# A change to a kernel

A Trainium2 kernel in raw Bass. Each change is traced through the code before it is run; then its result is given, and at the end why.

## The inputs

From the reference program:

~~~python
D_MODEL = 1024
BATCH = 1
SEQ = 1024
DEPTH = 1
SSM_WIDTH = D_MODEL // 2
SSM_GROUP = 16
SSM_GROUPS = SSM_WIDTH // SSM_GROUP
SSM_STATE = 64
N_HEADS = 8
HEAD_DIM = 64
ATTN_WIDTH = N_HEADS * HEAD_DIM
KV_DIM = HEAD_DIM
IDX_HEADS = 4
IDX_DIM = 64
INDEX_TOPK = 256
Q_BLOCK = 128
N_BRANCH = 2
D_FF = -(-8 * D_MODEL // (3 * 256)) * 256
RMS_EPS = 1e-6
DT_MIN = 1e-3
DT_MAX = 1e-1
IN_SIZES = (SSM_WIDTH, ATTN_WIDTH, KV_DIM, KV_DIM, IDX_HEADS * IDX_DIM, IDX_DIM, IDX_HEADS, N_BRANCH * D_MODEL)
IN_COLS = sum(IN_SIZES)
IN_SPLITS = tuple(int(s) for s in np.cumsum(IN_SIZES)[:-1])
DEPTH_2 = 2
SSD_HEAD_DIM = 64
SSD_WIDTH = D_MODEL
SSD_HEADS = SSD_WIDTH // SSD_HEAD_DIM
SSD_GROUPS = 4
SSD_STATE = 128
SSD_CONV = 4
SSD_CHUNK = 128
SSD_CONV_CH = SSD_WIDTH + 2 * SSD_GROUPS * SSD_STATE
DA_QK_DIM = 64
DA_V_DIM = 128
DA_HEADS = D_MODEL // DA_V_DIM
DA_QK_WIDTH = DA_HEADS * 2 * DA_QK_DIM
DA_WIDTH = DA_HEADS * DA_V_DIM
REL_BUCKETS = 32
REL_MAX_DIST = 128
def setup_inputs(seed=0):
    out = dict(first_inputs(seed))
    for name, value in second_inputs(seed + 1).items():
        if name != "x":
            out[name + "_2"] = value
    return out
def setup_inputs(seed=0):
    import zlib
    import numpy as np
    out = dict(_drawn_inputs(seed))
    spreads = {}
    factors = {'norm1_g': 3.127,
     'A_re': 8.0,
     'B_re': 3.105,
     'B_im': 3.172,
     'C_re': 3.15,
     'C_im': 3.205,
     'b_glu': 8.0,
     'q_norm_g': 8.0,
     'k_norm_g': 8.0,
     'idx_k_norm_g': 6.019}
    for name, (base, spread) in spreads.items():
        noise = np.random.default_rng([zlib.crc32(name.encode()), seed]).standard_normal(out[name].shape)
        drawn = base * np.exp(spread * noise) if base else spread * noise
        out[name] = __import__('jax').numpy.asarray(drawn.astype(out[name].dtype))
    for name, factor in factors.items():
        out[name] = (out[name] * factor).astype(out[name].dtype)
    return out
~~~

## The kernel

This version passes the check below. Parts that the changes do not touch are left out, as marked.

~~~python
from contextlib import ExitStack
import numpy as np
import concourse.bass as bass
from concourse import mybir
from concourse.alu_op_type import AluOpType as ALU
F32 = mybir.dt.float32
F32R = mybir.dt.float32r
U32 = mybir.dt.uint32
ACT = mybir.ActivationFunctionType
AX = mybir.AxisListType
P = 128
L = 1024
D = 1024
# ... lines 14 to 17 left out
DMA = 16
HUGE = 1e30
class Place:
    left = []
    def __init__(self, nc, tag):
        self.nc, self.tag, self.ctx, self.signals, self.numbers = nc, tag, ExitStack(), ExitStack(), []
        self.cleared = []
    def __enter__(self):
        self.ctx.__enter__()
        return self
    def __exit__(self, *a):
        for place in self.cleared:
            place.signals.close()
        if self.numbers and a[0] is None:
            Place.left.append(self)
        return self.ctx.__exit__(*a)
    def close(self):
        self.__exit__(None, None, None)
    def clear_left(self, eng):
        numbers = sorted(n for place in Place.left for n in place.numbers)
        runs = []
        for n in numbers:
            if runs and runs[-1][1] == n:
                runs[-1][1] = n + 1
            else:
                runs.append([n, n + 1])
        for first, end in runs:
            eng.sem_clear(range(first, end))
        self.cleared, Place.left = self.cleared + Place.left, []
    def sb(self, name, shape, dt=F32, side="left"):
        return self.ctx.enter_context(self.nc.sbuf_tensor(f"{self.tag}_{name}", shape, dt, side=side))
    def ps(self, name, shape, dt=F32):
        return self.ctx.enter_context(self.nc.psum_tensor(f"{self.tag}_{name}", shape, dt))
    def sem(self, name):
        sem = self.signals.enter_context(self.nc.semaphore(f"{self.tag}_{name}"))
        self.numbers.append(sem.num)
        return sem
    def store_sem(self, name):
        return self.nc.alloc_semaphore(f"{self.tag}_{name}")
class Link:
    def __init__(self, eng, sem):
        self.eng, self.sem, self.base, self.n = eng, sem, 0, 0
# ... lines 60 to 106 left out
        self.raw = pl.sb("first_raw", [P, KD, cols])
# ... lines 108 to 116 left out
class FirstItems:
# ... lines 118 to 149 left out
    def close(self):
        self.place.close()
class FirstTiles:
# ... lines 153 to 177 left out
    def close(self):
        self.place.close()
# ... lines 180 to 205 left out
        self.raw = pl.sb("raw", [P, KD, 2 * P])
# ... lines 207 to 212 left out
        self.w_ld = [pl.sem(f"chunk_loaded{s}") for s in range(2)]
# ... lines 214 to 342 left out
S_GROUPS, S_CH, S_N = 32, 16, 64
S_J = S_GROUPS // 2
S_T = 8
S_C = L // S_T
S_W = S_GROUPS * S_CH
S_E, S_CP = 2 * S_J * S_C, 2 * S_J * (S_T + 1) * S_CH
# ... lines 349 to 354 left out
        self.wide = late.sb("s_wide", [P, S_CP], side="right")
        self.Wn = late.sb("s_Wn", [P, 2, S_J, S_T, S_CH], side="right")
        self.E = self.wide[:, 0:S_E].rearrange("p (a j c) -> p a j c", a=2, c=S_C)
        self.CP = self.wide[:, :].rearrange("p (a j k q) -> p a j k q", a=2, j=S_J, q=S_CH)
# ... lines 359 to 387 left out
def first_projection(nc, tag, XT, segments, pre, ss, kept):
# ... lines 389 to 395 left out
    at, PW, cB, CP, Wn, E = ss.at, ss.PW, ss.cB, ss.CP, ss.Wn, ss.E
# ... lines 397 to 399 left out
    with Place(nc, tag) as pl:
        raw = pre.raw
        ws = [pre.ws, pl.sb("ws", [P, 2, KD, NC], F32R)]
        stage = pl.sb("stage", [P, B, NC])
        acc = pl.ps("acc", [P, B, NC])
        w_ld = pl.sem("w_loaded")
# ... lines 406 to 593 left out
def reduce_blocks(nc, tag, AT, W, TW, res, out, g, begun, spare, long, short, turns=None, XT=None, pre=None, after=(), room=None):
# ... lines 595 to 616 left out
    with Place(nc, tag) as pl:
# ... lines 618 to 636 left out
        acc = pl.ps("acc", [P, 2, HT, NC])
# ... lines 638 to 695 left out
        with nc.Block(no_gpsimd_drain=True) as block:
# ... lines 697 to 815 left out
            def _(dve):
                def add(name, t):
                    b, late, right = INTO[name]
                    part = y[:, late * HT + t, right * NC:(right + 1) * NC]
# ... lines 820 to 919 left out
def reduce_tokens_seven(nc, tag, AT, W, res, out, g, begun, turns, X7, W_next):
# ... lines 921 to 925 left out
    with Place(nc, tag) as pl:
# ... lines 927 to 931 left out
        acc = pl.ps("acc", [P, HT, 2, NC])
# ... lines 933 to 972 left out
        with nc.Block(no_gpsimd_drain=True) as block:
# ... lines 974 to 1133 left out
            def _(pool):
# ... lines 1135 to 1138 left out
                for i in range(N):
# ... lines 1140 to 1150 left out
                    if p and 2 <= k < 6:
# ... lines 1152 to 1155 left out
                        X7.add(pool, X7.raw, k - 2).then_inc(pre_sum, 1)
# ... lines 1157 to 1159 left out
def swiglu_up(nc, tag, X7, Wg, Wu, hT, begun, outputs):
# ... lines 1161 to 1168 left out
    with Place(nc, tag) as pl:
        ws, w_ld, feature = X7.slots, X7.w_ld, X7.feature
        p1, u2, u3, gate0 = (pl.sb(n, [P, NC]) for n in ("p1", "u2", "u3", "gate0"))
# ... lines 1172 to 1177 left out
        acc = pl.ps("acc", [P, 2, 3, NC])
# ... lines 1179 to 1213 left out
        with nc.Block(no_gpsimd_drain=True) as block:
            @block.sync
            def _(sp):
# ... lines 1217 to 1228 left out
                for c in range(2, chunks):
                    sp.wait_ge(split, turn[at["P3", c - 2]])
                    for u, v in enumerate((Wgv, Wuv)):
                        sp.dma_start(X7.weights(c)[:, :, u * P:(u + 1) * P], v[:, :, c * P:(c + 1) * P]).then_inc(w_ld[c % 2], DMA)
# ... lines 1233 to 1277 left out
            def _(act):
                def round_operand(i):
# ... lines 1280 to 1285 left out
                    elif c:
                        act.wait_ge(w_ld[c % 2], (c + c % 2) // 2 * 2 * DMA)
# ... lines 1288 to 1297 left out
                def keep_first(c):
# ... lines 1299 to 1301 left out
                    act.activation(p1[:, :], acc[:, c % 2, 0, :], ACT.Copy).then_inc(p1_kept, 1)
# ... lines 1303 to 1338 left out
            def _(dve):
# ... lines 1340 to 1343 left out
                def sum_first(c):
# ... lines 1345 to 1347 left out
                    dve.tensor_tensor(gate0[:, :], acc[:, c % 2, 1, :], p1[:, :], ALU.add).then_inc(gate0_in, 1)
                def next_sums(c, some):
                    dve.wait_ge(split, turn[at["P3", c - 1]])
                    if some[0] == 0:
                        dve.wait_ge(w_ld[c % 2], (c + c % 2) // 2 * 2 * DMA)
# ... lines 1353 to 1422 left out
            def _(pool):
# ... lines 1424 to 1426 left out
                for c in range(chunks):
                    pool.wait_ge(h0, c + 1)
                    pool.dma_start(hT[c * P:(c + 1) * P, 0:NC], gate0[:, :]).then_inc(out_st[0], DMA)
                    pool.wait_ge(gate1_out, c + 1)
                    pool.tensor_tensor(up1[:, :], up1[:, :], gate1[:, :], ALU.mult).then_inc(h1, 1)
# ... lines 1432 to 1438 stand in the diff
        raw = pl.sb("raw", [P, 2, KS, D])
        w = pl.sb("w", [P, 2, 2, KS, D], F32R)
        y = pl.sb("y", [P, 2, 2, KS, L], F32R)
        g = pl.sb("g", [P, 2, 2, NC])
# ... lines 1443 to 1449 stand in the diff
        first = pl.sem("first_branch_summed")
        summed = pl.sem("group_summed")
# ... lines 1452 to 1454 left out
        src = [(t, x, b, k) for b in range(2) for k in range(KS) for t, x in (((ysT, yaT)[b], y), ((Ws, Wa)[b], w))]
        with nc.Block(no_gpsimd_drain=True) as block:
# ... lines 1457 to 1462 stand in the diff
                for i in range(G):
                    n, h, s = i // 2, i % 2, i % 2
                    if i >= 2:
                        sp.wait_ge(gated, i - 1)
                    for b in range(2):
                        sp.dma_start(g[:, s, b, :], gT[b * D + n * P:b * D + (n + 1) * P,
# ... lines 1469 to 1473 left out
            def _(pe):
# ... lines 1475 to 1478 left out
                for b in range(2):
                    for k in range(KS):
                        pe.wait_ge(split, 2 * (b * KS + k + 1))
# ... lines 1482 to 1493 left out
            def _(dve):
                for i, (_, t, b, k) in enumerate(src):
                    dve.wait_ge(rounded, i + 1)
                    dve.tensor_tensor(t[:, b, 1, k], raw[:, i % 2, k], t[:, b, 0, k].bitcast(F32), ALU.subtract).then_inc(split, 1)
                for i in range(G):
# ... lines 1499 to 1503 left out
                    dve.tensor_tensor(part[:, s, :, :], acc[:, i % 4, :, :], g[:, s, :, :], ALU.mult).then_inc(gated, 1)
# ... lines 1505 to 1507 left out
            def _(pool):
                pl.clear_left(pool)
                for i in range(G):
# ... lines 1511 to 1514 left out
                    pool.tensor_tensor(m[:, s, :], part[:, s, 0, :], part[:, s, 1, :], ALU.add).then_inc(merged, 1)
            @block.scalar
            def _(act):
                for i, (_, t, b, k) in enumerate(src):
                    act.wait_ge(raw_ld[i], DMA)
                    act.activation(t[:, b, 0, k], raw[:, i % 2, k], ACT.Copy).then_inc(rounded, 1)
                for i in range(G):
                    n, h, s = i // 2, i % 2, i % 2
                    act.wait_ge(merged, i + 1)
                    act.dma_start(mT[n * P:(n + 1) * P, h * NC:(h + 1) * NC], m[:, s, :]).then_inc(out_st[s], DMA)
# ... lines 1525 to 1528 left out
A_H, A_D = 8, 64
I_H = 4
# ... lines 1531 to 1536 left out
def sparse_prepare(nc, tag, p1, gains, F, V, wi, ident, ss, kept):
# ... lines 1538 to 1540 left out
    with Place(nc, tag) as pl:
# ... lines 1542 to 1548 left out
        acc = pl.ps("acc", [P, B, NC])
# ... lines 1550 to 1564 left out
        with nc.Block(no_gpsimd_drain=True) as block:
            @block.sync
            def _(sp):
                def rows(t):
                    if t >= 2:
                        sp.wait_ge(scaled, t - 1)
                    sp.dma_start(row[:, t % 2, :], p1[t * P:(t + 1) * P, Q0:Q0 + R]).then_inc(ld[t % 2], DMA)
                def store(i):
                    n, b = i // 2, i % B
                    sp.wait_ge(moved, i + 1)
                    if i % 2 == 0:
                        sp.dma_start(kept["WT"][:, n * NC:(n + 1) * NC], stage[:, b, :]).then_inc(out_st[b], DMA)
                    else:
                        g = 8 * (n // 2) + n % 2
                        sp.dma_start(kept["K"][:, g:g + 7:2, :], stage[0:S_CH, b, :].rearrange("p (g m) -> p g m", m=P)).then_inc(out_st[b], DMA)
# ... lines 1580 to 1596 left out
            def _(pool):
# ... lines 1598 to 1600 left out
                pool.memset(V[:, :, A_D:2 * A_D], 1.0).then_inc(ones, 1)
# ... lines 1602 to 1612 left out
            def _(act):
                def move(i):
# ... lines 1615 to 1620 left out
                    else:
                        act.activation(stage[0:S_CH, b, :], acc[0:S_CH, b, :], ACT.Copy).then_inc(moved, 1)
# ... lines 1623 to 1640 left out
            def _(dve):
                link = Link(dve, chain)
                for t in range(TT):
# ... lines 1644 to 1663 left out
                    dve.tensor_tensor(F[:, :, t * P:(t + 1) * P], pT[:, s, :, :],
                                      gc[:, :].unsqueeze(2).to_broadcast([P, 8, P]), ALU.mult).then_inc(stored, 1)
# ... lines 1666 to 1690 left out
SEARCH_BITS = 31
def search_constants():
    by_act = [qb >= TT - 2 for qb in range(TOPK // P, TT)]
    width = [(qb + 1) * P for qb in range(TOPK // P, TT)]
    bits = [1 << (SEARCH_BITS - 1 - i) for i in range(SEARCH_BITS)]
    plus = [1 << 31 if a else 0 for a in by_act]
    minus = [p ^ 0xFFFFFFFF for p in plus]
    least = np.array([2 * TOPK - w if a else TOPK for a, w in zip(by_act, width)], np.float32).view(np.uint32)
    return np.array(bits + plus + minus + [int(x) for x in least], np.uint32)
def masks_and_gates(nc, tag, F, wi, M, XT, Wg, gT, constants):
# ... lines 1701 to 1704 left out
    NB = len(blocks)
    ON_ACT = (NB - 2, NB - 1)
    ON_DVE = tuple(range(NB - 2))
    width = [(qb + 1) * P for qb in blocks]
    start = [sum(width[:b]) for b in range(NB)]
    ROUNDS = SEARCH_BITS + 1
    NCONST = SEARCH_BITS + 3 * NB
    Wv = Wg.rearrange("(k p) n -> p k n", p=P)
    def evicted_after(i):
        return max(0, min(chunks * G, int((4.1 * (i + 1) + 3) / 5.5)))
    with Place(nc, tag) as pl:
# ... lines 1716 to 1722 stand in the diff
        stage = pl.sb("stage", [P, B, NC])
        acc = pl.ps("acc", [P, 2, 2, NC])
# ... lines 1725 to 1731 stand in the diff
        relu = pl.sem("relu_done")
        used = pl.sem("relu_used")
        hid = pl.sem("unseen_hidden")
        chain = pl.sem("dve")
        probed = pl.sem("probe_ready")
# ... lines 1737 to 1743 left out
        w_ld = [pl.sem(f"w_loaded{s}") for s in range(2)]
# ... lines 1745 to 1757 left out
        with nc.Block(no_gpsimd_drain=True) as block:
            @block.sync
            def _(sp):
                def load(c):
                    sp.dma_start(w[:, c % 2, :, :], Wv[:, :, c * CW:(c + 1) * CW]).then_inc(w_ld[c % 2], DMA)
# ... lines 1763 to 1799 left out
            def _(act):
# ... lines 1801 to 1813 left out
                for i in range(ROUNDS):
                    act.wait_ge(probed, i + 1)
# ... lines 1816 to 1839 left out
            def _(dve):
                link = Link(dve, chain)
                link(dve.memset(word[:, :, :], 0))
                for b in range(NB):
                    for h in range(I_H):
                        dve.wait_ge(relu, b * I_H + h + 1)
                        out, one = scores(b), wi[:, blocks[b], h:h + 1]
# ... lines 1847 to 1851 left out
                        ins.then_inc(used, 1)
                dve.wait_ge(c_ld, DMA)
# ... lines 1854 to 1863 stand in the diff
                                                    accum_out=found[:, b:b + 1]))
                    link.wait()
# ... lines 1866 to 1877 stand in the diff
                        link.mark(dve.tensor_scalar(junk(b), scores(b), limit[:, b:b + 1], 0.0, ALU.is_gt, ALU.add,
                                                    accum_out=above[:, b:b + 1]))
                    link.wait()
                last = slice(ON_ACT[0], NB)
                count_above(ON_ACT)
                dve.tensor_scalar(enough[:, last], above[:, last], float(TOPK), None, ALU.is_ge)
# ... lines 1884 to 1887 left out
                link(dve.copy_predicated(level[:, last], enough[:, last], lowest[:, last].bitcast(U32)))
                count_above(range(NB))
# ... lines 1890 to 1903 left out
                dve.wait_ge(masked, NB)
            @block.gpsimd
            def _(pool):
                pl.clear_left(pool)
                def split_chunk(c):
                    s = c % 2
                    pool.wait_ge(w_ld[s], (c // 2 + 1) * DMA)
# ... lines 1911 to 1917 left out
                pool.memset(M[:, 0:n], 0.0).then_inc(zeroed, 1)
# ... lines 1919 to 1923 left out
                for b in range(NB):
# ... lines 1925 to 1932 left out
                for j in range(1, NB):
                    b, tie, _ = tail(j)
# ... lines 1935 to 1941 stand in the diff
    TURN_U, SUM_IN, SUM_OUT, TURN_Y, MIX = 0, 8, 16, 24, 32
    WIDE, HALF = NC, S_J * S_C // 2
    place = {}
    for k in range(8):
        place[2 + k // 2, k % 2] = TURN_U + k
        place[6 + k // 2, k % 2] = SUM_IN + k
# ... lines 1948 to 1954 stand in the diff
        S = pl.sb("S", [P, 3, L])
        E = pl.sb("E", [P, 2, L])
        ET = pl.sb("ET", [P, 2, TT, 2, P])
        least = pl.sb("least", [P, 4, 1])
        part = pl.sb("part", [P, 2, P])
        yo = pl.sb("yo", [P, L])
        s_wide = pl.sb("s_wide", [P, S_E])
# ... lines 1962 to 1964 left out
        acc = pl.ps("acc", [P, 4, P])
        four = pl.sb("four", [P, 4, 4 * L])
        quarter = [four[:, q, :] for q in range(4)]
        uc = quarter[0].rearrange("c (s f) -> c s f", s=S_T)
        U = quarter[1].rearrange("p (g c) -> p g c", c=S_C)
        w_glu = quarter[1][:, 0:4 * S_W].rearrange("p (k n) -> p k n", k=4)
        ug = quarter[2].rearrange("c (g s q) -> c g s q", s=S_T, q=S_CH)
        w = quarter[2].rearrange("p (j a c) -> p a j c", a=2, c=S_C)
        yS = quarter[2].rearrange("p (k t) -> p k t", k=4)
        WT = quarter[3].rearrange("p (a j n) -> p a j n", a=2, n=P)
        z = quarter[3].rearrange("p (a n) -> p a n", a=2)
# ... lines 1976 to 1983 stand in the diff
        k_split = pl.sem("keys_split")
        x_hi = pl.sem("hi_of_queries")
        x_split = pl.sem("queries_split")
# ... lines 1987 to 1992 left out
        inv = pl.sem("inverse_ready")
# ... lines 1994 to 2002 stand in the diff
        in_sum = pl.sem("inputs_summed")
        in_moved = pl.sem("input_sums_moved")
        skipped = pl.sem("skip_ready")
        scan = pl.sem("scan")
        scanned = pl.sem("states_ready")
# ... lines 2008 to 2018 left out
        with nc.Block(no_gpsimd_drain=True) as block:
            @block.sync
# ... lines 2021 to 2027 stand in the diff
                sp.wait_ge(zeroed, 1)
                for s in range(S_T):
                    sp.dma_start(MTa[s * S_CH:(s + 1) * S_CH, :, s * S_CH:P],
                                 kept["K"][:, 0:S_GROUPS // 2, 0:P - s * S_CH]).then_inc(mta_ld, DMA)
                sp.wait_ge(zeroed, 2)
                for s in range(S_T):
                    for a in range(2):
# ... lines 2035 to 2053 stand in the diff
                def lower_queries(h):
                    pool.wait_ge(x_hi, h + 2)
                    for a in range(2):
                        pool.tensor_tensor(X[A_D:P, h % 2, a, :], F[a * A_D:(a + 1) * A_D, h, :],
                                           X[a * A_D:(a + 1) * A_D, h % 2, a, :].bitcast(F32), ALU.subtract).then_inc(x_split, 1)
                    pool.wait_ge(x_split, 2 * h + 4)
                pool.memset(MTa[:, :, :], 0.0).then_inc(zeroed, 1)
                pool.wait_ge(zeroed, 1)
# ... lines 2062 to 2072 stand in the diff
                            pool.memset(z[:, :, 0:HALF], 0.0).then_inc(zeroed, 1)
                            pool.wait_ge(zeroed, 2)
                        half = slice(q * NC, (q + 1) * NC)
                        pool.wait_ge(o_mv, h * TT + 4 * (q + 1))
                        pool.dma_start(yT[h * P:(h + 1) * P, half], yo[:, half]).then_inc(out_st[q], DMA)
                for q in range(2):
                    pool.wait_ge(out_st[q], PAIRS * DMA)
            @block.tensor
            def _(pe):
                def logits(n):
                    h, qb, a = n // N, n % N // 2, n % 2
                    if n == 0:
                        pe.wait_ge(x_split, 2)
                    elif n % N == 0 or n == N // 2:
                        pe.wait_ge(x_split, 2 * h + 4)
# ... lines 2088 to 2112 left out
                def turn_inputs(k):
                    if k == 0:
                        pe.wait_ge(regrouped, S_T)
# ... lines 2116 to 2120 left out
                def sum_inputs(k):
                    if k == 0:
                        pe.wait_ge(u_moved, 8)
                        pe.wait_ge(wt_ld, DMA)
                    else:
                        pe.wait_ge(in_moved, k)
                    for q in range(4):
                        j = 4 * (k % 4) + q
                        for a in range(2):
                            rows = slice(a * S_N, (a + 1) * S_N)
                            mm = pe.matmul(acc[rows, q, :], WT[:, k // 4, j, rows], U[:, 2 * j + a, :],
                                           start=True, stop=True, skip_group_check=True)
                    mm.then_inc(in_sum, 1)
                def sum_outputs(k):
# ... lines 2135 to 2151 stand in the diff
                    if s == 0:
                        pe.wait_ge(out_add, 8)
                    else:
                        pe.wait_ge(y_moved, s)
                    for f in range(4):
                        mm = pe.transpose(acc[:, f, :], uc[:, s, f * P:(f + 1) * P], ident[:, :])
                    mm.then_inc(y_made, 1)
                def mix_outputs(i):
                    n, h = i // 2, i % 2
                    if i == 0:
                        pe.wait_ge(y_moved, S_T)
                        pe.wait_ge(w_ld, DMA)
# ... lines 2164 to 2194 left out
            def _(dve):
                link = Link(dve, scan)
                def mask(n):
# ... lines 2198 to 2202 left out
                    dve.tensor_tensor_reduce(S[:, n % 3, 0:wide], pS[:, a, :, :].rearrange("p a b -> p (a b)")[:, 0:wide],
                                             M[:, mask_at(qb):mask_at(qb) + wide], -A_D ** -0.5, -GONE, ALU.add, ALU.min,
                                             least[:, n % 4, :]).then_inc(masked, 1)
                def finish(q):
                    qb = q % TT
                    dve.wait_ge(o_out, q + 1)
                    dve.reciprocal(part[:, q % 2, :], part[:, q % 2, :]).then_inc(inv, 1)
                    dve.wait_ge(inv, q + 1)
                    y = yo[:, qb * P:(qb + 1) * P]
# ... lines 2212 to 2222 stand in the diff
                        yield
                        link(dve.tensor_tensor(t2, wi, ei, ALU.mult))
# ... lines 2225 to 2227 left out
                        link.mark(dve.tensor_tensor(t1, wi, er, ALU.mult))
                        yield
                        link(dve.tensor_tensor(t2, wr, ei, ALU.mult))
# ... lines 2231 to 2233 left out
                        link(dve.tensor_scalar(t1, er, 0.0, None, ALU.mult))
# ... lines 2235 to 2242 left out
                        zr, zi, er, ei = zr[:, :, 0:n], zi[:, :, 0:n], er[:, :, 0:n], ei[:, :, 0:n]
# ... lines 2244 to 2249 left out
                        for a in range(2):
                            rows = slice(a * S_N, (a + 1) * S_N)
                            link.mark(dve.tensor_tensor(w[0:S_N, a, j, 1:S_C], x1[rows], x2[rows], ALU.subtract))
                            yield
                        link.wait()
                        link.mark(dve.tensor_tensor(x1, zr, ei, ALU.mult))
                        yield
                        link(dve.tensor_tensor(x2, zi, er, ALU.mult))
                        yield
                        for a in range(2):
                            rows = slice(a * S_N, (a + 1) * S_N)
                            link.mark(dve.tensor_tensor(w[S_N:P, a, j, 1:S_C], x1[rows], x2[rows], ALU.add))
                            yield
                        link.wait()
                        dve.sem_inc(scanned, 1)
# ... lines 2265 to 2271 stand in the diff
                    dve.wait_ge(mixed, i + 1)
                    if i == 0:
                        dve.wait_ge(bias_ld, DMA)
# ... lines 2275 to 2290 left out
                dve.tensor_tensor(K[:, 1, :], F[:, 4, :], K[:, 0, :].bitcast(F32), ALU.subtract).then_inc(k_split, 1)
                for half in range(2):
                    cols = slice(half * NC, (half + 1) * NC)
                    dve.wait_ge(x_hi, half + 1)
                    for a in range(2):
                        dve.tensor_tensor(X[A_D:P, 0, a, cols], F[a * A_D:(a + 1) * A_D, 0, cols],
                                          X[a * A_D:(a + 1) * A_D, 0, a, cols].bitcast(F32), ALU.subtract).then_inc(x_split, 1)
                steps = scan_states()
                mask(0)
                for n in range(ITEMS + 2):
                    if n + 1 < ITEMS:
                        mask(n + 1)
                    if n % 2 == 0 and n >= 4:
# ... lines 2304 to 2309 stand in the diff
                            next(steps, None)
                    if MULT_AT <= n < MULT_AT + 4:
                        gate_output(2 * (n - MULT_AT))
                        gate_output(2 * (n - MULT_AT) + 1)
                finish(ITEMS // 2 - 1)
            @block.scalar
            def _(act):
                def upper_queries(h, cols=slice(0, L)):
                    if h >= 2:
                        act.wait_ge(dots, (h - 1) * N)
                    act.activation(X[0:A_D, h % 2, 0, cols], F[0:A_D, h, cols], ACT.Copy)
# ... lines 2321 to 2323 left out
                def exps(n):
# ... lines 2325 to 2329 left out
                    act.activation(E[:, a, 0:wide], S[:, n % 3, 0:wide], ACT.Exp, scale=-1.0, bias=least[:, n % 4, :]).then_inc(expd, 1)
# ... lines 2331 to 2347 left out
                def regroup():
                    act.wait_ge(uc_ld, DMA)
                    for s in range(S_T):
                        act.activation(ug[:, :, s, :], uc[:, s, :].rearrange("c (g q) -> c g q", q=S_CH),
                                       ACT.Copy).then_inc(regrouped, 1)
# ... lines 2353 to 2367 left out
                act.activation(K[:, 0, :], F[:, 4, :], ACT.Copy).then_inc(k_hi, 1)
# ... lines 2369 to 2371 left out
                for n in range(ITEMS):
# ... lines 2373 to 2383 left out
                    if n == GELU_AT:
                        act.wait_ge(out_add, 8)
                        for s in range(S_T):
                            act.activation(uc[:, s, :], uc[:, s, :], ACT.Gelu_apprx_tanh).then_inc(gelu, 1)
# ... lines 2388 to 2408 left out
def even_inputs(nc, tag, XT, pre, rest, Wx, Wqk, qkT, Wdt, cw, cb, ident, bcT, xbt, rel_bias, one_hot, skew, far, lam, lam_src, mixer):
# ... lines 2410 to 2423 left out
    with Place(nc, tag) as pl:
# ... lines 2425 to 2455 left out
        p1, u2, u3 = (stage[:, q, :] for q in range(3))
# ... lines 2457 to 2462 left out
        w_ld = [pl.sem(f"w_loaded{s}") for s in range(2)]
# ... lines 2464 to 2475 left out
        kept = pl.sem("tokens_moved")
# ... lines 2477 to 2530 left out
        with nc.Block(no_gpsimd_drain=True) as block:
            @block.sync
            def _(sp):
# ... lines 2534 to 2539 left out
                for c, (W, dst, func, col) in enumerate(chunks):
# ... lines 2541 to 2544 left out
                    sp.dma_start(w[c % 2][:, :, :], W.rearrange("(k p) n -> p k n", p=P)[:, :, col:col + NC]).then_inc(w_ld[c % 2], DMA)
# ... lines 2546 to 2560 left out
            def _(pe):
# ... lines 2562 to 2579 left out
                def turn(q):
                    pe.wait_ge(gated, q + 1)
                    if q:
                        pe.wait_ge(kept, q)
# ... lines 2584 to 2640 left out
            def _(act):
# ... lines 2642 to 2669 left out
                def keep(q):
# ... lines 2671 to 2673 left out
                    act.activation(t[:, q % 2, :, :], pT, ACT.Copy).then_inc(kept, 1)
                def part(c, which, src):
# ... lines 2676 to 2761 left out
            def _(dve):
# ... lines 2763 to 2813 left out
                def part(c, which, src):
# ... lines 2815 to 2894 left out
            def _(pool):
                pl.clear_left(pool)
                mixer.make_masks(pool)
                def make_sums(c):
# ... lines 2899 to 2901 left out
                    raw = raw_of(c)
# ... lines 2903 to 2964 left out
class MixerStart:
# ... lines 2966 to 3001 left out
        link = self.link = Link(dve, self.chain)
# ... lines 3003 to 3041 left out
    def close(self):
        self.place.close()
class AttentionStart:
# ... lines 3045 to 3054 left out
    def load_near(self, sp):
        n = D_H * SKEW - 1
        ahead = self.skew[P - 1:P - 1 + P * n].rearrange("(p n) -> p n", n=n)
# ... lines 3058 to 3075 left out
    def close(self):
        self.place.close()
def ssd_mixer(nc, tag, mixer, attention, xbt, bcT, z, norm_w, ident, yT):
# ... lines 3079 to 3081 left out
    with Place(nc, tag) as pl:
# ... lines 3083 to 3107 left out
        w_ld = pl.sem("norm_weight_loaded")
# ... lines 3109 to 3391 left out
def diff_attend(nc, tag, start, far, lam, subln, ident, flip, yT, begun):
    N = 2 * TT
    with Place(nc, tag) as pl:
# ... lines 3395 to 3399 left out
        E = pl.sb("E", [P, 2, 2, L])
# ... lines 3401 to 3413 left out
        w_ld = pl.sem("weight_loaded")
# ... lines 3415 to 3427 left out
        kept = pl.sem("output_kept")
# ... lines 3429 to 3688 left out
R_H, R_D = 16, 128
# ... lines 3690 to 3704 left out
def odd_recurrence(nc, tag, XT, W, lower, masks, norm_w, ident, yT, pre, begun, KE):
    C = TT
# ... lines 3707 to 3735 left out
    with Place(nc, tag) as pl:
        raw = pre.raw
# ... lines 3738 to 3743 left out
        F = pl.sb("F", [P, 3, L])
        V = pl.sb("V", [P, 2, C, R_D])
# ... lines 3746 to 3757 left out
        acc = pl.ps("acc", [P, 2, NC])
# ... lines 3759 to 3767 left out
        w_ld = pl.sem("w_loaded")
# ... lines 3769 to 3814 left out
        with nc.Block(no_gpsimd_drain=True) as block:
            @block.sync
            def _(sp):
                def load(o):
# ... lines 3819 to 3821 left out
                    for i in range(2):
                        col = (2 * what + i) * R_W + h * R_D
                        sp.dma_start(raw[:, :, i * P:(i + 1) * P], Wv[:, :, col:col + P]).then_inc(w_ld, DMA)
# ... lines 3825 to 3925 left out
            def _(dve):
# ... lines 3927 to 3938 left out
                def take(n, u, i):
# ... lines 3940 to 3943 left out
                    if i < 2:
                        out, mask = AT[:, s, 4 * i:4 * i + 4, :], mk[:, 2 * LEVELS * HP:].unsqueeze(1).to_broadcast([P, 4, P])
                        data = pA[:, u % 2, :].rearrange("p (c t) -> p c t", t=P)
                        dve.copy_predicated(out, mask, data).then_inc(at, 1)
# ... lines 3948 to 4015 left out
            def _(act):
# ... lines 4017 to 4047 left out
                def step(n, j):
# ... lines 4049 to 4071 left out
                    if Pn and j == 4:
# ... lines 4073 to 4077 left out
                        act.activation(F[:, h % 3, :], F[:, h % 3, :], ACT.Sigmoid).then_inc(sg, 1)
# ... lines 4079 to 4081 left out
                    if Pn and j == 5:
# ... lines 4083 to 4086 left out
                        act.activation(BB[:, sb, :], F[:, (n + 1) % 3, :], ACT.Ln).then_inc(lf, 1)
# ... lines 4088 to 4104 left out
            def _(pool):
                pl.clear_left(pool)
                def rounded_part(o):
                    pool.wait_ge(w_ld, o * 2 * DMA)
                    if o >= 2:
                        pool.wait_ge(summed, 4 * (o - 1))
                    pool.tensor_copy(ws[o % 2][:, 0], raw[:, :, :]).then_inc(rounded, 1)
# ... lines 4112 to 4161 left out
def build_program(nc, a, out):
    def scratch(name, *shape):
        return nc.dram_tensor(name, shape, F32, kind="Internal").ap()
    p1 = scratch("first_projection", L, WI0 + I_H)
    kept = {"E": scratch("scan_decays", P, S_E), "m8": scratch("scan_radius", P, S_J), "CP": scratch("scan_out", P, S_CP),
            "WT": scratch("scan_in", P, 2 * S_J * P), "K": scratch("scan_kernels", S_CH, S_GROUPS, P)}
    gT = scratch("gates", 2 * D, L)
    ysT, yaT, mT = scratch("y_ssm", S_W, L), scratch("y_att", A_H * A_D, L), scratch("merged", D, L)
# ... lines 4170 to 4174 left out
    yT, x3 = scratch("y_even", 2 * D, L), scratch("x3", L, D)
    yhT = scratch("y_odd", R_W, L)
    TW = [scratch(f"weight_sums_{n}", a[n].shape[1] // 2, 4 * NC) for n in ("w_ffn_down", "even_w_out_2", "odd_w_out_2")]
    Place.left = []
    with ExitStack() as ctx:
        ident = ctx.enter_context(nc.sbuf_tensor("ident", [P, P], F32))
        make_identity(nc, ident)
        s5 = {n: a[n][0] for n in ("D_skip", "w_glu", "b_glu")}
        w = a["w_in"][0]
        with ExitStack() as first:
            XT = first.enter_context(nc.sbuf_tensor("l0_XT", [P, 2, KD, L], F32R, side="right"))
            late = Place(nc, "l0s").__enter__()
            with Place(nc, "l0w") as pw:
                pre = FirstChunk(pw, NC, [w[:, 0:NC]])
                ss = StateSpace(pw, late, a["s_parameters"])
                input_norm(nc, "l0_norm", a["x"][0], a["norm1_g"][0], XT, ident, pre, ss)
                first_projection(nc, "in", XT, ((w[:, 0:2 * NC], p1[:, 0:2 * NC], False, ACT.Copy),
                                                (w[:, 2 * NC:WI0 + I_H], p1[:, 2 * NC:WI0 + I_H], False, ACT.Copy)), pre,
                                 ss, kept)
            with Place(nc, "att") as pa:
                F = pa.sb("F", [P, 8, L])
                V = pa.sb("V", [P, TT, 2 * A_D])
                wi = pa.sb("wi", [P, TT, I_H])
                M = pa.sb("M", [P, mask_at(TT)])
                sparse_prepare(nc, "ap", p1, (a["q_norm_g"][0], a["k_norm_g"][0], a["idx_k_norm_g"][0]), F, V, wi, ident, ss, kept)
                late.close()
# ... lines 4201 to 4209 stand in the diff
                               raw_w[:3], down_place.sb("split", [P, 6 * D], F32R, side="right"))
        with Place(nc, "ffn") as pl:
            chunks = a["w_ffn_gate"].shape[2] // P
            X7 = SevenProducts(pl, begun, following, [a[n][0][:, 0:P] for n in ("w_ffn_gate", "w_ffn_up")], chunks)
            reduce_tokens_seven(nc, "out1", mT, a["w_out"][0], a["x"][0], x1, a["norm2_g"][0], begun, (ident, ident), X7,
# ... lines 4215 to 4219 left out
        dif = ctx.enter_context(Place(nc, "dif"))
        far = dif.sb("far", [P, D_H])
        lam = dif.sb("lam", [P, 1])
        flip = dif.sb("flip", [P, P])
# ... lines 4224 to 4245 left out
        raw = tiles_of(out2_place.sb("raw", [P, 6 * NC], side="right"))
        begun = FirstTiles(yT, a["even_w_out_2"][0], out2_place, raw[:3], raw[3:], out2_place.sb("split", [P, 6 * D], F32R, side="right"))
# ... lines 4248 to 4297 left out
~~~

## The check

Each version is built for the chip and then run in the instruction-level simulator with its race detector on. The run must end, and the outputs must be finite and agree with the reference within bounds. A version can fail by a data race, a semaphore race, a deadlock, NaN or inf, wrong values, a read of memory that it has not written, or a refusal by the build. The simulator fills memory that was never written with NaN and refuses most reads of bytes that still belong to an earlier tile.

## Change 1, to the kernel above

~~~diff
--- before.py
+++ after.py
@@ -1432,7 +1432,7 @@
                     pool.wait_ge(h1, c + 1)
                     pool.dma_start(hT[c * P:(c + 1) * P, NC:2 * NC], up1[:, :]).then_inc(out_st[1], DMA)
     return [(out_st[s], chunks * DMA) for s in range(2)] + [(b_st[s], len(range(s, len(blocks), 2)) * DMA) for s in range(2)]
-def merge_branches(nc, tag, ysT, yaT, Ws, Wa, gT, mT, begun):
+def merge_branches(nc, tag, ysT, yaT, Ws, Wa, gT, mT, begun, ahead):
     KS = 4
     G = 2 * KD
     with Place(nc, tag) as pl:
@@ -1443,7 +1443,7 @@
         part = pl.sb("part", [P, 2, 2, NC])
         m = pl.sb("m", [P, 2, NC])
         acc = pl.ps("acc", [P, 4, 2, NC])
-        raw_ld = [pl.sem(f"raw_loaded{i}") for i in range(4 * KS)]
+        raw_ld = ahead + [pl.sem(f"raw_loaded{i}") for i in range(2 * KS - 1, 4 * KS)]
         rounded = pl.sem("operand_rounded")
         split = pl.sem("operand_split")
         g_ld = [pl.sem(f"gates_loaded{s}") for s in range(2)]
@@ -1457,6 +1457,8 @@
             @block.sync
             def _(sp):
                 for i, (t, _, b, k) in enumerate(src):
+                    if i < len(ahead):
+                        continue
                     if b:
                         sp.wait_ge(split, i + 1 - 2 * KS)
                     sp.dma_start(raw[:, i % 2, k, :], t[k * P:(k + 1) * P, :]).then_inc(raw_ld[i], DMA)
@@ -1716,7 +1718,7 @@
         rel = pl.sb("rel", [P, I_H, L])
         score = pl.sb("score", [P, sum(width)])
         const = pl.sb("const", [P, NCONST], U32)
-        word = pl.sb("word", [P, 6, NB], U32)
+        word = pl.sb("word", [P, 4, NB], U32)
         count = pl.sb("count", [P, 4, NB])
         w = pl.sb("w", [P, 2, KD, CW])
         ws = pl.sb("ws", [P, 2, 2, KD, CW], F32R)
@@ -1725,7 +1727,7 @@
         g_acc = pl.ps("g_acc", [P, B, NC])
         bits, plus, minus = const[:, 0:SEARCH_BITS], const[:, SEARCH_BITS:SEARCH_BITS + NB], const[:, SEARCH_BITS + NB:SEARCH_BITS + 2 * NB]
         least = const[:, SEARCH_BITS + 2 * NB:].bitcast(F32)
-        value, flip, trial, probe, enough, level = (word[:, i, :] for i in range(6))
+        value, probe, enough, level = (word[:, i, :] for i in range(4))
         found, above, rest, lowest = (count[:, i, :] for i in range(4))
         c_ld = pl.sem("constants_loaded")
         ready = pl.sem("product_ready")
@@ -1854,10 +1856,9 @@
                 dve.wait_ge(hid, NB)
                 for i in range(ROUNDS):
                     if i == 0:
-                        dve.tensor_copy(probe, trial).then_inc(probed, 1)
+                        dve.tensor_copy(probe, value).then_inc(probed, 1)
                     else:
-                        link(dve.tensor_tensor(trial, value, bits[:, i - 1:i].to_broadcast([P, NB]), ALU.bitwise_or))
-                        dve.tensor_tensor(probe, trial, flip, ALU.bitwise_xor).then_inc(probed, 1)
+                        dve.tensor_tensor(probe, value, bits[:, i - 1:i].to_broadcast([P, NB]), ALU.bitwise_xor).then_inc(probed, 1)
                     dve.wait_ge(probed, i + 1)
                     for b in ON_DVE:
                         link.mark(dve.tensor_scalar(junk(b), scores(b), probe.bitcast(F32)[:, b:b + 1], 0.0, ALU.is_ge, ALU.add,
@@ -1866,12 +1867,11 @@
                     dve.wait_ge(counted, (i + 1) * len(ON_ACT))
                     link(dve.tensor_tensor(enough, found, least, ALU.is_ge))
                     if i == 0:
-                        link(dve.tensor_copy(flip, minus))
-                        link(dve.copy_predicated(flip, enough, plus))
+                        link(dve.tensor_copy(value, minus))
+                        link(dve.copy_predicated(value, enough, plus))
                     else:
-                        link(dve.copy_predicated(value, enough, trial))
-                link(dve.tensor_tensor(flip, flip, plus, ALU.bitwise_xor))
-                link(dve.tensor_tensor(level, value, flip, ALU.bitwise_xor))
+                        link(dve.copy_predicated(value, enough, probe))
+                link(dve.tensor_tensor(level, value, plus, ALU.bitwise_xor))
                 limit = level.bitcast(F32)
                 def count_above(some):
                     for b in some:
@@ -1935,7 +1935,7 @@
                     if j >= 2:
                         pool.wait_ge(chosen, j - 1)
                     pool.tensor_scalar(tie, scores(b), level.bitcast(F32)[:, b:b + 1], None, ALU.is_equal).then_inc(tied, 1)
-def attend_and_scan(nc, tag, F, V, M, ident, yT, p1, prm, kept, ysT):
+def attend_and_scan(nc, tag, F, V, M, ident, yT, p1, prm, kept, ysT, W_ssm, ahead):
     PAIRS = A_H // 2
     N = 2 * TT
     ITEMS = PAIRS * N
@@ -1948,7 +1948,7 @@
         place[38 + k, 1] = SUM_OUT + k
         place[46 + k // 2, k % 2] = TURN_Y + k
         place[50 + k, 1] = MIX + k
-    SCAN_AT, GELU_AT, SIGMOID_AT, MULT_AT = 11, 45, 58, 58
+    SKIP_AT, SCAN_AT, GELU_AT, SIGMOID_AT, MULT_AT = 2, 11, 45, 58, 58
     with Place(nc, tag) as pl:
         X = pl.sb("X", [P, 2, 2, L], F32R)
         K = pl.sb("K", [P, 2, L], F32R)
@@ -1976,8 +1976,8 @@
         MTa = pl.sb("MTa", [P, S_GROUPS // 2, P])
         MTb = z[:, :, 0:HALF].rearrange("p a (g n) -> p a g n", n=P)
         mix = quarter[3].rearrange("p (i n) -> p i n", i=8)
-        decay = s_wide[:, :].rearrange("p (a j c) -> p a j c", a=2, c=S_C)
-        CP = s_wide[:, :].rearrange("p (j a n) -> p a j n", a=2, n=P)
+        decay = s_wide[:, :].rearrange("p (e a j c) -> p a e j c", e=2, a=2, c=S_C)
+        CP = s_wide[:, :].rearrange("p (e a j n) -> p a e j n", e=2, a=2, n=P)
         t1, t2 = (F[:, r, :].rearrange("p (j c) -> p j c", c=S_C) for r in (5, 6))
         skip_w, m8, bias = F[:, 7, 0:S_W], F[:, 7, S_W:S_W + S_J], F[:, 7, S_W + S_J:S_W + S_J + 4]
         k_hi = pl.sem("hi_of_keys")
@@ -1994,9 +1994,10 @@
         o_mv = pl.sem("output_moved")
         o_out = pl.sem("output_bank_emptied")
         out_st = [pl.store_sem(f"out_stored{q}") for q in range(2)]
-        uc_ld, wt_ld, e_ld, cp_ld, mta_ld, mtb_ld, w_ld, skip_ld, bias_ld, m8_ld = (
-            pl.sem(n) for n in ("inputs_loaded", "in_weights_loaded", "decays_loaded", "out_weights_loaded", "first_kernels_loaded", "second_kernels_loaded",
+        uc_ld, wt_ld, e_ld, mta_ld, mtb_ld, w_ld, skip_ld, bias_ld, m8_ld = (
+            pl.sem(n) for n in ("inputs_loaded", "in_weights_loaded", "decays_loaded", "first_kernels_loaded", "second_kernels_loaded",
                                 "mix_weights_loaded", "skip_loaded", "mix_bias_loaded", "radius_loaded"))
+        cp_ld = [pl.sem(f"out_weights_loaded{e}") for e in range(2)]
         regrouped = pl.sem("inputs_regrouped")
         u_made = pl.sem("inputs_turned")
         u_moved = pl.sem("turned_inputs_moved")
@@ -2021,7 +2022,9 @@
             def _(sp):
                 sp.dma_start(uc, p1[:, 0:S_W].rearrange("(c s) f -> c s f", s=S_T)).then_inc(uc_ld, DMA)
                 sp.dma_start(WT, kept["WT"].rearrange("p (a j n) -> p a j n", a=2, n=P)).then_inc(wt_ld, DMA)
-                sp.dma_start(s_wide[:, :], kept["E"]).then_inc(e_ld, DMA)
+                for e in range(2):
+                    sp.dma_start(decay[:, :, e], kept["E"].rearrange("p (a e n) -> p a e n", a=2, e=2)[:, :, e, :]
+                                 .rearrange("p a (j c) -> p a j c", c=S_C)).then_inc(e_ld, DMA)
                 sp.dma_start(m8, kept["m8"]).then_inc(m8_ld, DMA)
                 sp.dma_start(skip_w, prm["D_skip"].partition_broadcast(P)).then_inc(skip_ld, DMA)
                 sp.dma_start(bias, prm["b_glu"].rearrange("(k p) -> p k", p=P), allow_slow_non_contiguous=True).then_inc(bias_ld, DMA)
@@ -2035,19 +2038,26 @@
                         g = S_GROUPS // 2 + a * S_GROUPS // 4
                         sp.dma_start(MTb[s * S_CH:(s + 1) * S_CH, a, :, s * S_CH:P],
                                      kept["K"][:, g:g + S_GROUPS // 4, 0:P - s * S_CH]).then_inc(mtb_ld, DMA)
-                sp.wait_ge(scanned, 2)
-                for part in range(2):
-                    for a in range(2):
-                        sp.dma_start(CP[part * S_N:(part + 1) * S_N, a, :, :],
-                                     kept["CP"].rearrange("p (b j m) -> p b j m", b=2, j=S_J)[a * S_N:(a + 1) * S_N, part, :,
-                                                                                               S_CH:S_CH + P]).then_inc(cp_ld, DMA)
+                for e in range(2):
+                    sp.wait_ge(scanned, e + 1)
+                    for part in range(2):
+                        for a in range(2):
+                            sp.dma_start(CP[part * S_N:(part + 1) * S_N, a, e, :, :],
+                                         kept["CP"].rearrange("p (b j m) -> p b j m", b=2, j=S_J)[
+                                             a * S_N:(a + 1) * S_N, part, e * S_J // 2:(e + 1) * S_J // 2, S_CH:S_CH + P]
+                                         ).then_inc(cp_ld[e], DMA)
                 sp.wait_ge(out_sum, 8)
                 sp.dma_start(w_glu, prm["w_glu"].rearrange("(k p) n -> p k n", p=P)).then_inc(w_ld, DMA)
+                sp.wait_ge(x_split, 2 * PAIRS + 2)
+                for k in range(3):
+                    sp.dma_start(F[:, 4 + k, :], W_ssm[k * P:(k + 1) * P, :]).then_inc(ahead[2 * k + 1], DMA)
                 for i in range(8):
                     n, h = i // 2, i % 2
                     sp.wait_ge(gated, i + 1)
                     sp.dma_start(ysT[n * P:(n + 1) * P, h * NC:(h + 1) * NC], yS[:, n, h * NC:(h + 1) * NC]).then_inc(s_st, DMA)
                 sp.wait_ge(s_st, 8 * DMA)
+                for k in range(4):
+                    sp.dma_start(F[:, k, :], ysT[k * P:(k + 1) * P, :]).then_inc(ahead[2 * k], DMA)
             @block.gpsimd
             def _(pool):
                 pl.clear_left(pool)
@@ -2062,11 +2072,6 @@
                 for h in range(PAIRS):
                     if h + 1 < PAIRS:
                         lower_queries(h + 1)
-                    if h == 0:
-                        pool.wait_ge(skip_ld, DMA)
-                        pool.wait_ge(regrouped, S_T)
-                        pool.tensor_tensor(uc, uc, skip_w.unsqueeze(1).to_broadcast([P, S_T, S_W]), ALU.mult).then_inc(skipped, 1)
-                        pool.wait_ge(skipped, 1)
                     for q in range(2):
                         if (h, q) == (1, 0):
                             pool.wait_ge(scanned, 1)
@@ -2135,17 +2140,19 @@
                     if k == 0:
                         pe.wait_ge(in_moved, 8)
                         pe.wait_ge(scanned, 2)
-                        pe.wait_ge(cp_ld, 4 * DMA)
+                        pe.wait_ge(cp_ld[0], 4 * DMA)
                         pe.wait_ge(mta_ld, S_T * DMA)
                         pe.wait_ge(mtb_ld, 2 * S_T * DMA)
                     else:
                         pe.wait_ge(out_add, k)
+                    if k == 4:
+                        pe.wait_ge(cp_ld[1], 4 * DMA)
                     for q in range(4):
                         j = 4 * (k // 2) + q
                         g = 2 * j + k % 2
                         kernel = MTa[:, g, :] if g < S_GROUPS // 2 else MTb[:, g // (S_GROUPS // 4) - 2, g % (S_GROUPS // 4), :]
                         pe.matmul(acc[:, q, :], U[:, g, :], kernel, start=True, stop=False)
-                        mm = pe.matmul(acc[:, q, :], w[:, k % 2, j, :], CP[:, k % 2, j, :], start=False, stop=True)
+                        mm = pe.matmul(acc[:, q, :], w[:, k % 2, j, :], CP[:, k % 2, j // (S_J // 2), j % (S_J // 2), :], start=False, stop=True)
                     mm.then_inc(out_sum, 1)
                 def turn_outputs(s):
                     pe.wait_ge(gelu, s + 1)
@@ -2212,11 +2219,11 @@
                     dve.tensor_tensor(y, y, part[:, q % 2, :], ALU.mult).then_inc(o_mv, 1)
                 def scan_states():
                     dve.wait_ge(in_moved, 8)
-                    dve.wait_ge(e_ld, DMA)
+                    dve.wait_ge(e_ld, 2 * DMA)
                     dve.wait_ge(m8_ld, DMA)
                     for part in range(2):
                         j = slice(part * S_J // 2, (part + 1) * S_J // 2)
-                        wr, wi, er, ei = w[:, 0, j, :], w[:, 1, j, :], decay[:, 0, j, :], decay[:, 1, j, :]
+                        wr, wi, er, ei = w[:, 0, j, :], w[:, 1, j, :], decay[:, 0, part], decay[:, 1, part]
                         zf = [z[:, q, part * HALF:(part + 1) * HALF] for q in range(2)]
                         zr, zi = (q.rearrange("p (j c) -> p j c", c=S_C) for q in zf)
                         link.mark(dve.tensor_tensor(t1, wr, er, ALU.mult))
@@ -2265,7 +2272,7 @@
                 def add_output(k):
                     dve.wait_ge(out_sum, k + 1)
                     if k == 0:
-                        dve.wait_ge(skipped, 1)
+                        dve.wait_ge(skipped, S_T)
                     yv = uc[:, :, (k // 2) * P:(k // 2 + 1) * P].rearrange("c s (j a q) -> c a j s q", a=2, q=S_CH)[:, k % 2]
                     dve.tensor_tensor(yv, acc[:, :, :].rearrange("c g (s q) -> c g s q", q=S_CH), yv, ALU.add).then_inc(out_add, 1)
                 def move_mix(i):
@@ -2304,6 +2311,12 @@
                         finish((n - 4) // 2)
                     scan_part(n, 0)
                     scan_part(n, 1)
+                    if SKIP_AT <= n < SKIP_AT + S_T:
+                        s = n - SKIP_AT
+                        if s == 0:
+                            dve.wait_ge(skip_ld, DMA)
+                        dve.wait_ge(regrouped, s + 1)
+                        dve.tensor_tensor(uc[:, s, :], uc[:, s, :], skip_w, ALU.mult).then_inc(skipped, 1)
                     if n >= SCAN_AT:
                         next(steps, None)
                         if n % N >= N // 2:
@@ -4201,9 +4214,12 @@
                 masks_and_gates(nc, "am", F, wi, M, XT, w[:, WI0 + I_H:], gT,
                                 a["search_constants"])
                 first.close()
-                attend_and_scan(nc, "aa", F, V, M, ident, yaT, p1, s5, kept, ysT)
+                merge_place = Place(nc, "merge_first").__enter__()
+                ahead = [merge_place.sem(f"raw_loaded{i}") for i in range(7)]
+                attend_and_scan(nc, "aa", F, V, M, ident, yaT, p1, s5, kept, ysT, a["w_proj_ssm"][0], ahead)
         begun = FirstItems(nc, "out1_first", mT, a["w_out"][0], 1)
-        merge_branches(nc, "merge", ysT, yaT, a["w_proj_ssm"][0], a["w_proj_attn"][0], gT, mT, begun)
+        merge_branches(nc, "merge", ysT, yaT, a["w_proj_ssm"][0], a["w_proj_attn"][0], gT, mT, begun, ahead)
+        merge_place.close()
         down_place = Place(nc, "down_first").__enter__()
         raw_w = tiles_of(begun.w[:, :, :].rearrange("p a n -> p (a n)"))
         following = FirstTiles(hT, a["w_ffn_down"][0], down_place, tiles_of(begun.a[:, :, :].rearrange("p a n -> p (a n)")) + raw_w[3:],
~~~

### Trace

1. Inventory, in diff order.
 - `merge_branches` takes `ahead`. `raw_ld` becomes `ahead` plus new semaphores, and `sp` skips the first `len(ahead)` loads.
 - `masks_and_gates`: `word` shrinks from 6 to 4 rows. `flip` and `trial` disappear, and the search keeps `value` already flipped.
 - `attend_and_scan`: new arguments and `SKIP_AT`. `decay` and `CP` get a half index `e`, `cp_ld` becomes two semaphores, and E loads in two DMAs.
 - CP loads per half after `scanned` e+1. `sp` also loads `W_ssm` rows into `F[:, 4..6]` and `ysT` rows into `F[:, 0..3]`.
 - The skip product moves from Pool to DVE, eight slices, with `skipped` reaching `S_T`.
 - `build_program` opens `merge_place` with seven semaphores and closes it after the merge.

2. Semaphore list. `2 * KS - 1` is 7, so `raw_ld` has 7 + 9 = 16 entries, matching the 16 items of `src`. Item 7 is the first one loaded in the merge. With b = 0 it has no `split` wait. It writes `raw[:, 1, 3, :]`, which no early load fills.

3. Which item lies where? `src` runs b, k, then (ysT, Ws): i = 2k is `ysT` tile k in `raw[:, 0, k]`, and i = 2k+1 is `Ws` tile k in `raw[:, 1, k]`. Flattened these are rows k and 4+k of eight 1024-wide rows. The early DMAs write `F[:, k, :]` with `ahead[2 * k]` for k = 0..3, and `F[:, 4 + k, :]` with `ahead[2 * k + 1]` for k = 0..2. Indices 0..6 are each raised once by 16, and Act waits `raw_ld[i]` for DMA. The numbering agrees.

4. Do `raw` and `F` share bytes? `F` is the first left-side tensor of `att`, after `ident`. `raw` is the first tensor of the merge place, also with the default left side. Both hold 8 * 1024 * 4 = 32768 bytes per partition. `XT` and the state-space late tensors are on the right. `FirstItems` allocates in left-out lines; if it took left space the addresses would part, but nothing printed shows that. The bytes are written through the name `F` and read through `raw`. Allocation issues no instruction in this raw kernel, so written bytes stay written. This is the riskiest new access.

5. May `F[:, 4..6]` be overwritten when `sp` does it? `F[:, 4]` is read by Act and DVE for K before DVE's first `x_split`. `F[:, 5]` and `F[:, 6]` are `t1` and `t2` of the scan. `out_sum` 8 needs PE past `pe.wait_ge(scanned, 2)`, and `scanned` follows `link.wait()`. `x_split` totals 4 from DVE plus 2 each for h = 1, 2, 3, so 10; the wait is 2*4+2 = 10. Both waits can be met and cover the readers.

6. `F[:, 0..3]`: the query readers are Act (upper halves, signalled by `x_hi`, which Pool waits at h+2), DVE for h = 0 and Pool for h = 1..3. All precede `x_split` = 10. The DRAM source `ysT` is read after `sp.wait_ge(s_st, 8 * DMA)`, the full completion of eight stores. The Trainium skill's DMA page asks for exactly that wait, since a shared queue does not order dependent DMAs. `F[:, 7]`, holding skip, radius and bias, is untouched until the merge block.

7. Can a clear strike `ahead`? `merge_place` is not in `Place.left` during `aa` or the merge, because it exits afterwards. Its numbers come from free ones; a number is freed only when the place that cleared it exits. `aa`'s Pool clears only numbers of exited places, which are still held. After `merge_place.close()` the numbers enter `Place.left`, with every wait on them already passed. The total cannot be formed; the growth is about eight.

8. Search. Old: trial = value | bit, probe = trial ^ flip. With V = value ^ flip and the bit still clear in value, probe = V ^ bit, as the new line computes. Round 0: `value` is 0 from the memset, probe 0; then V = minus, or plus where enough. Later, V becomes probe where enough, equal to trial ^ flip. At the end old level = value ^ flip ^ plus = V ^ plus. These are equal bit for bit.

9. Hazards there. `value` is updated through `link(...)`, which waits before the next `probe` write. `probe` is rewritten only after `counted` for Act's readers and after the linked `copy_predicated`. DVE waits `probed` before reading it. `c_ld` is waited before `bits`. Four rows unpack into four names, and the memset covers the whole of `word`.

10. E layout. `S_E` = 2*16*128 = 4096. In `s_wide` order (e a j c), half e occupies elements 2048e to 2048e+2047. The source view (a e n), n = 1024, selects j = 8e..8e+7, so `decay[:, 0, part]` equals the former j slice. Shapes are [128, 2, 8, 128] on both sides. `e_ld` receives 32 and is waited at `2 * DMA`.

11. CP overlay. The CP half e occupies the same 2048 elements as decay half e, and is loaded after `scanned` e+1, when part e has finished. Part 1 reads only the other half. Source: 4608 = 2*16*144, slice 16:144 is 128 wide, 8 j values; the destination is [64, 8, 128]. Four DMAs raise each `cp_ld[e]` to 64. PE k = 0..3 uses j 0..7, half 0; k = 4 waits `cp_ld[1]` and uses j 8..11. The indices `j // 8`, `j % 8` match.

12. Deadlock around `sp`? It waits `zeroed` 2, which Pool raises after `scanned` 1, and then `scanned` 1 and 2. DVE's scan waits nothing that `sp` loads later. This closes.

13. Skip on DVE. At n = 2..9, s = 0..7, DVE waits `regrouped` s+1, so Act has read `uc[:, s, :]` before the in-place product. `skip_ld` is waited once. `add_output(0)` waits `skipped` 8, reached at n = 9; the outputs start at 38. Both operands are [128, 512] in SBUF from partition 0, legal for DVE.

14. Could DVE at n = 2 block Act's regroup? PE turns inputs from item 2 and needs `regrouped` 8, so Act regroups around there. `mask(3)` is issued before the skip of n = 2, so Act's exps up to item 3 have their masks. The call site is left out, but the printed placement gives no cycle. Pool loses its `regrouped` and `skipped` waits; its next use of the quarters is `z`, guarded by `scanned` 1.

15. Weighing. The arithmetic and overlays agree, and the waits cover each overwrite. The riskiest access is the merge reading `raw` from bytes written as `F`, closed by the equal first-left placement of the two tensors and Act's `act.wait_ge(raw_ld[i], DMA)`. The remaining doubt is in the unseen side of `FirstItems` and in the hidden uses of `F` rows. The forecast is a pass.

Verdict before the run: it passes the check (chance of passing: 77 in 100).

### Result

The version read memory that it had not written, or went out of bounds.

~~~text
RuntimeError: Attempt to read data for sbuf tensor merge_raw (id: 57) accessed memory that's potentially conflicting with
  - att_F (line 48, 
~~~

## Trying a fix

The message, cut after `line 48,`, refuses a read of `merge_raw` (id 57) because its bytes still belong to `att_F`. The new DMAs in `attend_and_scan` write `F[:, 0..6]`; `merge_branches` skips these seven loads and reads a separate tensor, `raw = pl.sb("raw", [P, 2, KS, D])`. Both take 32768 bytes per partition, but an equal address does not hand written bytes to a new tensor. Step 4 named this access and wrongly accepted it. The skip, `if i < len(ahead): continue`, set it off by removing the writes through `raw`. A repair needs one allocation living through both blocks. A place opened before `att` and closed after the merge supplies it, with `raw` a four-dimensional view of `F`; reloading would abandon the early loads.

~~~diff
--- before.py
+++ after.py
@@ -1433,9 +1433,8 @@
                     pool.dma_start(hT[c * P:(c + 1) * P, NC:2 * NC], up1[:, :]).then_inc(out_st[1], DMA)
     return [(out_st[s], chunks * DMA) for s in range(2)] + [(b_st[s], len(range(s, len(blocks), 2)) * DMA) for s in range(2)]
-def merge_branches(nc, tag, ysT, yaT, Ws, Wa, gT, mT, begun, ahead):
+def merge_branches(nc, tag, ysT, yaT, Ws, Wa, gT, mT, begun, ahead, raw):
     KS = 4
     G = 2 * KD
     with Place(nc, tag) as pl:
-        raw = pl.sb("raw", [P, 2, KS, D])
         w = pl.sb("w", [P, 2, 2, KS, D], F32R)
         y = pl.sb("y", [P, 2, 2, KS, L], F32R)
@@ -4205,6 +4204,7 @@
                                                 (w[:, 2 * NC:WI0 + I_H], p1[:, 2 * NC:WI0 + I_H], False, ACT.Copy)), pre,
                                  ss, kept)
+            held = Place(nc, "held")
+            F = held.sb("F", [P, 8, L])
             with Place(nc, "att") as pa:
-                F = pa.sb("F", [P, 8, L])
                 V = pa.sb("V", [P, TT, 2 * A_D])
                 wi = pa.sb("wi", [P, TT, I_H])
@@ -4219,5 +4219,7 @@
                 attend_and_scan(nc, "aa", F, V, M, ident, yaT, p1, s5, kept, ysT, a["w_proj_ssm"][0], ahead)
         begun = FirstItems(nc, "out1_first", mT, a["w_out"][0], 1)
-        merge_branches(nc, "merge", ysT, yaT, a["w_proj_ssm"][0], a["w_proj_attn"][0], gT, mT, begun, ahead)
+        merge_branches(nc, "merge", ysT, yaT, a["w_proj_ssm"][0], a["w_proj_attn"][0], gT, mT, begun, ahead,
+                       F[:, :, :].rearrange("p (s k) d -> p s k d", s=2))
+        held.close()
         merge_place.close()
         down_place = Place(nc, "down_first").__enter__()
~~~

The early DMAs and the merge now name one live tensor. The view sends row k to `raw[:, 0, k]` and row 4+k to `raw[:, 1, k]`, matching items 2k and 2k+1. The removed `raw` had the same size, so the merge's total stays equal; the new place holds no semaphores. The main risk is `FirstItems`: it outlives the new place, and a left-side allocation there would break nested release. It likely lies on the right. A race hidden by the refusal could also appear; a pass is favoured. Chance of passing: 80 in 100.

The patched version passed the check.

The run confirms that one allocation, written and read as views of `F`, satisfies the check; the patched version was not run on a chip. The patch cures the fault: the shared storage no longer rests on two allocations happening to match. If the two did start at one address, the bytes move as before and, for a chip, the patch only quiets the check; the printed lines do not settle that. It keeps the early loads and adds no wait. That `FirstItems` lies on the right was a guess at left-out lines.

## Why change 1 failed

The check's stated rule decides: it refuses most reads of bytes that still belong to an earlier tile, and Act's read of `raw` was refused as one. Before the change, `sp` loaded all items of `src` through the merge's own tensor, so each read by Act followed a write to that same tensor.

On a chip, if both tensors start at one address, the bytes would be right and only the checker objects. The message proves overlap, not equal starts.

The trace in hindsight. Step 4 went wrong. It found the exact place, "The bytes are written through the name `F` and read through `raw`", then closed it with "Allocation issues no instruction in this raw kernel, so written bytes stay written". That argues about silicon, while the check stated with the kernel asks which tile the bytes belong to. Two `sb` calls, one in `pa` and one in `pl`, with `att` closed between them, showed the refusal before any run.

Step 4 also took equal addresses from allocation order, which `begun = FirstItems(...)` between them leaves open. Step 15 named this as the riskiest access and closed it with the equal placement and Act's wait on `raw_ld[i]`; neither makes `raw` the owner of those bytes. The patched version does so by making `raw` a view of `F`.

The deciding recounts in steps 2, 5, 8, 10 and 11 hold: 16 load semaphores, `x_split` at 10, V ^ `plus` for `level`, `e_ld` at 32 and `cp_ld[e]` at 64.

To carry over. When data is written through one tensor and read in a later stage, as with an early load, check that the read uses that same allocation or a view of it, still open. Most reads under a new `sb` name of bytes that only the older tensor wrote are refused by this checker, even at an equal address; bytes first written through the new tensor may be read.
